# A change to a kernel

A Trainium2 kernel in Tile. Each change is traced through the code before it is run; then its result is given, and at the end why.

## The inputs

From the reference program:

~~~python
D_MODEL = 1024
BATCH = 1
SEQ = 512
DEPTH = 2
DEC_BATCH = 8
DEC_SEQ = 1
PAST_LEN = 4096
PAGE_SIZE = 128
N_AB = (DEPTH + 1) // 2
N_C = DEPTH // 2
D_S5 = D_MODEL // 2
S5_GROUP = 16
S5_GROUPS = D_S5 // S5_GROUP
S5_STATE = 64
D_HG = D_MODEL // 2
HG_DK = 128
HG_HEADS = D_HG // HG_DK
HG_DV = D_HG // HG_HEADS
HG_CHUNK = 16
D_AB_IN = D_S5 + 4 * D_HG
D_CONF = D_MODEL
CONF_W = 31
N_MEM = 256
X_HEADS = 4
X_HEAD_DIM = D_MODEL // X_HEADS
D_FF = ((8 * D_MODEL // 3 + 127) // 128) * 128
FFN_W = 3
EPS = 1e-6
N_NORMS = 7
NG_MIX_PRE, NG_MIX_POST, NG_X_PRE, NG_X_POST, NG_FFN_PRE, NG_FFN_POST, NG_MEM = range(N_NORMS)
kernel_name = 'hybrid_s5_hgrn2_conformer_decoder_step'
~~~

The reference program's inputs, by name, type and shape:

~~~text
x_prompt: float32 [1, 512, 1024]
x_sample: float32 [8, 1, 1024]
cache_mem_k: float32 [2, 8, 256, 4, 256]
cache_mem_v: float32 [2, 8, 256, 4, 256]
state_s5_re: float32 [1, 8, 32, 64]
state_s5_im: float32 [1, 8, 32, 64]
state_hgrn: float32 [1, 8, 4, 128, 128]
state_conf: float32 [1, 8, 30, 1024]
state_ffn: float32 [2, 8, 2, 2816]
mem_prompt: float32 [1, 256, 1024]
norm_gains: float32 [2, 7, 1024]
w_ab_in: float32 [1, 1024, 2560]
w_ab_out: float32 [1, 1024, 1024]
s5_lambda_re: float32 [1, 32, 64]
s5_lambda_im: float32 [1, 32, 64]
s5_b_re: float32 [1, 32, 64, 16]
s5_b_im: float32 [1, 32, 64, 16]
s5_c_re: float32 [1, 32, 16, 64]
s5_c_im: float32 [1, 32, 16, 64]
s5_d: float32 [1, 512]
s5_log_dt: float32 [1, 32]
s5_w_glu: float32 [1, 512, 512]
s5_b_glu: float32 [1, 512]
hg_lb_logits: float32 [1, 512]
hg_gnorm: float32 [1, 512]
w_conf_in: float32 [1, 1024, 2048]
conf_dw: float32 [1, 31, 1024]
conf_dw_b: float32 [1, 1024]
conf_ln_g: float32 [1, 1024]
conf_ln_b: float32 [1, 1024]
w_conf_out: float32 [1, 1024, 1024]
w_xq: float32 [2, 1024, 1024]
w_xk: float32 [2, 1024, 1024]
w_xv: float32 [2, 1024, 1024]
w_xo: float32 [2, 1024, 1024]
w_ffn_in: float32 [2, 1024, 5632]
ffn_dw: float32 [2, 3, 2816]
ffn_dw_b: float32 [2, 2816]
w_ffn_out: float32 [2, 2816, 1024]
~~~

## The kernel

This version passes the check below. Parts that the changes do not touch are left out, as marked.

~~~python
import math
from contextlib import ExitStack
import numpy as np
import concourse.bass as bass
import concourse.tile as tile
from concourse import mybir
F32 = mybir.dt.float32
F32R = mybir.dt.float32r
I32 = mybir.dt.int32
AF = mybir.ActivationFunctionType
ALU = mybir.AluOpType
AX = mybir.AxisListType
PSUM = bass.MemoryType.PSUM
DRAM = bass.MemoryType.DRAM
P = 128
D = 1024
KC = D // P
LP = 512
NB = 8
NT = LP + NB
HALVES = ((256, 0, 256), (512, 256, 264))
HMAX = 264
TAIL = 3
FTAIL = 5
VP = (4, 1, 1)
RQ = (0,)
RF = ()
RC = ()
CUT0 = (2, 1)
CUTC = (2, 1)
CUTQ = (0, 1)
CUTF = (2, 1)
GW = (10, 11, 12, 13, 14)
HGRN = (('t', 0), ('L', (0, 1, 2, 3)), 0, ('L', (0, 1, 2, 3)), ('s', 0), ('t', 1), ('q', 0), 1, ('L', (0, 1, 2, 3)), ('s', 1), 2, ('q', 1), ('L', (0, 1, 2, 3)), ('t', 2), ('s', 2), ('q', 2), ('L', (0, 1, 2, 3)), ('L', (0, 1, 2, 3)), ('M',), ('o', 0), ('t', 3), ('L', (0, 1, 2, 3)), ('s', 3), ('q', 3), ('K', 0), 3, ('V', 0), ('K', 1), ('K', 2), ('V', 1), ('o', 2), ('N', 0), ('N', 1), 4, ('K', 3), ('V', 2), 5, ('V', 3), ('N', 2), ('N', 3), ('R',))
MEMN = (-1, -1, -1, -1)
MEMG = ((0, 1, 2, 3), ())
CPAIR = (1, 3)
NE = "VG"
LG = ((0, 0, 0), (0, 0, 0), (0, 1, 1))
POOL_TAPS = {1: 31, 4: 31, 6: 15}
CSTEP = 13
FILL = (4, 7)
NSOP = 7
START = (0, (0, 2, 0), 1, (2, 2, 0), (4, 4, 0), 2, (0, 4, 1), (4, 4, 1))
CVP = (0, 1, 0, 1, 0, 1, 0, 1, 0, 1, 0, 1, 0, 0, 0, 1)
SAFTER = ((), (), (), (0, 1), (2, 3), (4,), (5,), (6,))
ATT = 'p0 p1 s7 t0 m0 p2 t1 b0 b1 v0 b2 b3 p3 t2 b4 b5 t3 b6 b7 f0 v1'
DIRECT1 = 4
POOL_X = (3, 6, 7)
NPART = 6
DEPTH = 2
NM = 256
XH = 4
NFF = 22
QUARTERS = ((0, 6), (6, 12), (12, 17), (17, 22))
CW = 31
EPS = 1e-6
NG = 32
# ... lines 59 to 62 left out
HH = 4
G_MIX_PRE, G_MIX_POST, G_X_PRE, G_X_POST, G_FFN_PRE, G_FFN_POST, G_MEM = range(7)
_col = [0]
def _cols(n):
    a = _col[0]
    _col[0] += n
    return a
PC_G = _cols(DEPTH * 7 * KC)
PC_D = _cols(4)
PC_BG = _cols(4)
PC_LB = _cols(4)
PC_GN = _cols(4)
PC_CW = _cols(CW * KC)
PC_CB = _cols(KC)
PC_LG = _cols(KC)
PC_LNB = _cols(KC)
PC_FW = _cols(DEPTH * 3 * NFF)
PC_FB = _cols(DEPTH * NFF)
NPAR = _col[0]
_col[0] = 0
S_LR, S_LI, S_DT = _cols(16), _cols(16), _cols(16)
S_BR, S_BI, S_CR, S_CI = _cols(256), _cols(256), _cols(256), _cols(256)
S_H0 = _cols(256)
NS5P = _col[0]
NCONST = 256 + 128 + 8 + 1 + 8 + 8 + 1
NSLAB = 21
def trunk(ctx, tc, I, O, dbg=None):
    nc = tc.nc
    V, A, G, T = nc.vector, nc.scalar, nc.gpsimd, nc.tensor
    const = ctx.enter_context(tc.tile_pool(name="const", bufs=1))
    xres = ctx.enter_context(tc.tile_pool(name="xres", bufs=1))
    slabs = ctx.enter_context(tc.tile_pool(name="slabs", bufs=NSLAB))
    wpool = ctx.enter_context(tc.tile_pool(name="wpool", bufs=3))
    small = ctx.enter_context(tc.tile_pool(name="small", bufs=4))
    psA = ctx.enter_context(tc.tile_pool(name="psA", bufs=3, space=PSUM))
    psB = ctx.enter_context(tc.tile_pool(name="psB", bufs=2, space=PSUM))
    def slab(name, dt=F32, n=NT):
        return slabs.tile([P, n], dt, tag="slab", name=name)
    def halves(t):
        return [t[:, c0:c0 + m] for _, c0, m in HALVES]
    def xslab(name, hv):
        return slabs.tile([P, HMAX], F32R, tag="xn", name=name, bufs=32)[:, :HALVES[hv][2]]
    def pa(name):
        return psA.tile([P, 1024], F32, tag="pa", name=name)
    def pb(name):
        return psB.tile([P, 512], F32, tag="pb", name=name)
    def act(out, in_, f, **kw):
        A.activation(out, in_, f, **kw)
    def preload(f, src):
        t = small.tile([P, 1], F32, tag="tab", name="tab", bufs=1)
        act(t, src[:, 0:1], f, scale=0.0, bias=eps)
    def tt(e, out, a, b, op):
        e.tensor_tensor(out, a, b, op=op)
    def stt(out, in0, s, in1, op0, op1):
        V.scalar_tensor_tensor(out, in0, s, in1, op0=op0, op1=op1)
    def ts(e, out, in0, s1, s2, op0, op1=None):
        if op1 is None:
            e.tensor_scalar(out, in0, s1, None, op0=op0)
        else:
            e.tensor_scalar(out, in0, s1, s2, op0=op0, op1=op1)
    MUL, ADD, SUB = ALU.mult, ALU.add, ALU.subtract
    def f32(t):
        return t.bitcast(F32)
    par = const.tile([P, NPAR], F32, name="par")
    cst = const.tile([P, NCONST], F32, name="cst")
# ... lines 128 to 135 left out
    xt = xres.tile([P, KC, NT], F32, name="x")
    x = [xt[:, c] for c in range(KC)]
    def gain(l, kind, c):
        a = PC_G + (l * 7 + kind) * KC + c
        return par[:, a:a + 1]
    def pcol(base, c):
        return par[:, base + c:base + c + 1]
    def raw_w(src, nk=KC, n=P):
        raw = wpool.tile([P, nk, n], F32, tag="wraw", name="wraw", bufs=3)
        nc.sync.dma_start(raw, src)
        return raw
    def load_w(src, lo_eng=None, nk=KC, n=P, pool=None):
        raw = wpool.tile([P, nk, n], F32, tag="wraw", name="wraw", bufs=3)
        nc.sync.dma_start(raw, src)
        hi, lo = [], []
        step = nk if pool else (nk + 1) // 2
        for k0 in range(0, nk, step):
            m = min(step, nk - k0)
            if pool:
                h, w = (pool.tile([P, m, n], F32R, tag=t, name=t, bufs=FTAIL) for t in ("twh", "twl"))
            else:
                h = wpool.tile([P, m, n], F32R, tag="whi", name="whi", bufs=6)
                w = wpool.tile([P, m, n], F32R, tag="wlo", name="wlo", bufs=6)
            act(h, raw[:, k0:k0 + m], AF.Copy)
            tt(lo_eng or V, w, raw[:, k0:k0 + m], f32(h), SUB)
            hi += [h[:, k] for k in range(m)]
            lo += [w[:, k] for k in range(m)]
        return hi, lo
    def mm(ps, w, acts, hvs=(0, 1), last=True, first=True):
        wh, wl = w
        n = len(acts)
        for k, (hi, lo) in enumerate(acts):
            for i, (a, b) in enumerate(((wh, hi), (wh, lo), (wl, hi))):
                for hv in hvs:
                    o, _, m = HALVES[hv]
                    T.matmul(ps[:, o:o + m], a[k], b[hv],
                             start=first and k == 0 and i == 0,
                             stop=last and k == n - 1 and i == 2)
        return ps[:, 256:256 + NT]
    def project_first(acts, ws, raw=(), nrm=None, cut=0):
        pss = [pa("pf") for _ in ws]
        if nrm is not None:
            nrm.gather()
        for part in (slice(0, 2), slice(2, None)):
            for hv in range(2):
                for k in range(len(acts)):
                    for ps, w in list(zip(pss, ws))[part]:
                        mm(ps, (w[0][k:k + 1], w[1][k:k + 1]), acts[k:k + 1], (hv,),
                           first=k == 0, last=k == len(acts) - 1)
                if nrm is not None and (part.start or 0, hv) == cut:
                    nrm.finish()
        out = [ps[:, 256:256 + NT] for ps in pss]
        for i in raw:
            t = slab("raw")
            act(t, out[i], AF.Copy)
            out[i] = t
        return out
    def column_sums(accs, hv, issued=None):
        m = HALVES[hv][2]
        b = pb("pcs")
        for i, a in enumerate(accs):
            ins = T.matmul(b[:, :m], ones, a, start=i == 0, stop=i == len(accs) - 1)
        if issued is not None:
            issued.append(ins.ins if hasattr(ins, "ins") else ins)
        return b[:, :m]
    def rstd(accs, n, hv, y, s_, issued=None):
        y, s_ = halves(y)[hv], halves(s_)[hv]
        rstd_of(column_sums(accs, hv, issued), n, y, s_)
    def rstd_of(ps, n, y, s_):
        act(y, ps, AF.Abs_reciprocal_sqrt, scale=1.0 / n, bias=eps)
        act(s_, y, AF.Square, scale=math.sqrt(0.5 / n))
        stt(s_, ps, n * EPS, s_, ADD, MUL)
        V.scalar_tensor_tensor(y, s_, 1.5, y, op0=SUB, op1=MUL, reverse0=True)
    class Sum:
        def __init__(self, n, engines=(G,), direct=1):
            self.n, self.engines, self.direct = n, engines, direct
            self.i, self.accs = [0, 0], [{}, {}]
# ... lines 213 to 227 left out
        def parts(self, hv):
            return [halves(a)[hv] for a in self.accs[hv].values()]
    def half_split(src, g, name, hv, lo_eng=None):
        hi, lo = xslab(name + "h", hv), xslab(name + "l", hv)
        if g is None:
            act(hi, src, AF.Copy)
            tt(lo_eng or V, lo, src, f32(hi), SUB)
        else:
            act(hi, src, AF.Copy, scale=g)
            stt(lo, src, g, f32(hi), MUL, SUB)
        return hi, lo
    def split(src, g, name, lo_eng=None):
        a, b = [half_split(halves(src)[hv], g, name, hv, lo_eng) for hv in range(2)]
        return [a[0], b[0]], [a[1], b[1]]
    class Norm:
        def __init__(self, l, kind):
            self.l, self.kind = l, kind
            self.xs = [([None, None], [None, None]) for _ in range(KC)]
            self.sum = Sum(KC, tuple({'V': V, 'G': G}[c] for c in NE), 0)
            self.sq = [None] * KC
        def piece(self, c, hv):
            hi, lo = half_split(halves(x[c])[hv], gain(self.l, self.kind, c), "xn", hv)
            self.xs[c][0][hv], self.xs[c][1][hv] = hi, lo
        def squares(self, c, hv):
            if self.sq[c] is None:
                self.sq[c] = slab("sq")
            act(halves(self.sq[c])[hv], halves(x[c])[hv], AF.Square)
            self.sum.add(self.sq[c], (hv,))
        def gather(self):
            for hv in range(2):
                for c in range(KC):
                    self.squares(c, hv)
        def finish(self):
            self.r, s_ = slab("rstd"), slab("rs")
            for hv in range(2):
                rstd(self.sum.parts(hv), D, hv, self.r, s_)
    def out_proj(w_of, acts, l, kind, nxt, first=(), part=None, also={}):
        s = Sum(KC)
        part = part or {}
        ys = [part[n] if n in part else slab("y") for n in range(KC)]
        def load(n):
            if n in part:
                return load_w(w_of(n)[:, 4:8], nk=4)
            return load_w(w_of(n))
        def evac(n, ps, sq, y, sl):
            if n in part:
                tt(V, y[:, sl], y[:, sl], ps[:, sl], ADD)
                act(sq[:, sl], y[:, sl], AF.Square)
            else:
                act(y[:, sl], ps[:, sl], AF.Copy)
                act(sq[:, sl], ps[:, sl], AF.Square)
        def inputs(n):
            return acts[4:8] if n in part else acts
# ... lines 281 to 303 left out
        def __init__(self, gains, l=None, kind=None, loads=()):
            self.nrm = None if l is None else Norm(l, kind)
            self.loads, self.gains = loads, gains
            self.rp = self.rs = None
# ... lines 308 to 319 left out
            def ordered(f, *args):
                with tc.issue_after(last[0]) if last[0] is not None else ExitStack():
                    i = f(*args)
                last[0] = i.ins if hasattr(i, "ins") else i
            def scaled(c):
                ordered(V.scalar_tensor_tensor, ys[c][:, cs], ys[c][:, cs], self.gains[c], r, MUL, MUL)
            def added(c):
                ordered(lambda: V.tensor_tensor(x[c][:, cs], x[c][:, cs], ys[c][:, cs], op=ADD))
                self.follow(c, hv, cs)
# ... lines 329 to 342 left out
        def follow(self, c, hv, cs):
            if self.nrm is not None:
                self.nrm.piece(c, hv)
            else:
                nc.sync.dma_start(O["yT"][:, c, cs], x[c][:, cs])
    def mixer0(nxt):
        nc.sync.dma_start(par[:, :PC_D], I["par"][:, :PC_D])
        wu = []
        def load_x(c, n, hv):
            _, c0, m = HALVES[hv]
            nc.sync.dma_start(xt[:, c:c + n, c0:c0 + m], I["xT"][:, c:c + n, c0:c0 + m])
# ... lines 354 to 360 left out
        nrm = Norm(0, G_MIX_PRE)
        xs = nrm.xs
        for hv in range(2):
            for c in range(KC):
                nrm.piece(c, hv)
        def perm(ap):
            return ap.rearrange("p (s k) -> p k s", s=TS5)
        def nat(ap):
            return ap.rearrange("p (k s) -> p k s", s=TS5)
        ya = [None] * 4
        yb = [None] * 4
        with ExitStack() as es:
            s5 = es.enter_context(tc.tile_pool(name="s5", bufs=1))
            dram = es.enter_context(tc.tile_pool(name="s5d", bufs=1, space=DRAM))
            us = []
            ud = dram.tile([512, LP], F32, name="ud")
            uds = dram.tile([512, NB], F32, name="uds")
            yd = dram.tile([512, LP], F32, name="yd")
            yds = dram.tile([512, NB], F32, name="yds")
            kd = dram.tile([2, 16, 16, 256], F32, name="kd")
            def in_u(ps):
                u = slab("u")
                tt(V, perm(u[:, :LP])[:, 0:32, :], nat(ps[:, 0:256]), nat(r[:, 0:256]), MUL)
                tt(V, perm(u[:, :LP])[:, 32:64, :], nat(ps[:, 256:512]), nat(r[:, 256:512]), MUL)
                tt(V, u[:, LP:], ps[:, 512:520], r[:, LP:], MUL)
                f0 = len(us) * P
                nc.sync.dma_start(ud[f0:f0 + P, :], u[:, :LP])
                nc.sync.dma_start(uds[f0:f0 + P, :], u[:, LP:])
                us.append(u)
            sp = s5.tile([P, NS5P], F32, name="sp")
            nc.sync.dma_start(sp, I["s5p"])
            PW = s5.tile([P, 2, 9, 16], F32, name="PW")
            PA = s5.tile([P, 2, 9, 16], F32, name="PA")
            PR = s5.tile([P, 2, 16, 8], F32, name="PR")
            PO = s5.tile([P, 2, 16, 8], F32, name="PO")
            Ut = s5.tile([P, NG, U5], F32, name="U")
            BB = s5.tile([P, 2, 16, 16], F32, name="BB")
            pt_ = [s5.tile([P, 16], F32, name=f"pt{i}") for i in range(8)]
            cm1 = s5.tile([P, 4, 16], F32, name="cm1")
            cm2 = s5.tile([P, 4, 16], F32, name="cm2")
            def cmul(e, o_r, o_i, a_r, a_i, b_r, b_i, t1, t2):
                tt(e, t1, a_r, b_r, MUL)
                tt(e, t2, a_i, b_i, MUL)
                tt(e, o_r, t1, t2, SUB)
                tt(e, t1, a_r, b_i, MUL)
                tt(e, t2, a_i, b_r, MUL)
                tt(e, o_i, t1, t2, ADD)
            def powers(W):
                for n in (1, 2, 4):
                    bc = [W[:, i, n, :][:, None, :].to_broadcast([P, n, 16]) for i in range(2)]
                    cmul(V, W[:, 0, n + 1:2 * n + 1, :], W[:, 1, n + 1:2 * n + 1, :],
                         W[:, 0, 1:n + 1, :], W[:, 1, 1:n + 1, :], bc[0], bc[1],
                         cm1[:, :n, :], cm2[:, :n, :])
            ei_ = s5.tile([P, 16], I32, name="expi")
# ... lines 415 to 427 left out
            def s5_powers():
# ... lines 429 to 472 left out
                def v(o):
                    return sp[:, o:o + 256].rearrange("p (j c) -> p j c", c=16)
                b1 = s5.tile([P, 16, 16], F32, tag="sop", name="b1", bufs=NSOP)
                b2 = s5.tile([P, 16, 16], F32, tag="sop", name="b2", bufs=NSOP)
# ... lines 477 to 485 left out
            def sop(shape, name):
                return s5.tile(shape, F32, tag="sop", name=name, bufs=NSOP)
            xf = xt.rearrange("p c n -> p (c n)")
            TPt = [xf[:, h * 2048:(h + 1) * 2048].rearrange("p (g c t) -> p g c t", g=16, c=16)
                   for h in range(2)]
            c_r, c_n = (sp[:, o:o + 256].rearrange("p (j c) -> p j c", c=16) for o in (S_CR, S_CI))
            def s5_ops(hf):
                js = slice(hf * 8, hf * 8 + 8)
                X = [sop([P, 8, 16, 8], f"X{i}") for i in range(2)]
                full = [P, 8, 16, 8]
                pr = [PR[:, i, js, :][:, :, None, :].to_broadcast(full) for i in range(2)]
                bb = [BB[:, i, js, :][:, :, :, None].to_broadcast(full) for i in range(2)]
                t = sop([P, 8, 16, 8], "tX")
                tt(V, X[0], pr[0], bb[0], MUL)
                tt(V, t, pr[1], bb[1], MUL)
                tt(V, X[0], X[0], t, SUB)
                tt(V, X[1], pr[0], bb[1], MUL)
                tt(V, t, pr[1], bb[0], MUL)
                tt(V, X[1], X[1], t, ADD)
                M = [sop([P, 8, P], f"M{i}") for i in range(2)]
                for i in range(2):
                    ps = pa("pM")
                    for j in range(8):
                        T.transpose(ps[:, j * P:(j + 1) * P], X[i][:, j].rearrange("p c s -> p (c s)"), ident)
                    act(M[i].rearrange("p j n -> p (j n)"), ps, AF.Copy)
                pk = pa("pK")
                for j in range(8):
                    for g2 in range(2):
                        gp = slice(g2 * 64, g2 * 64 + 64)
                        o = g2 * 512 + j * 16
                        for i in range(2):
                            T.matmul(pk[:, o:o + 16], X[i][gp, j].rearrange("p c s -> p (c s)"),
                                     (c_r, c_n)[i][gp, hf * 8 + j], start=i == 0, stop=i == 1)
                KT = s5.tile([P, 256], F32, tag="KT", name="KT", bufs=1)
                act(KT.rearrange("p (j g c) -> p g j c", g=2, c=16),
                    pk.rearrange("p (g n) -> p g n", g=2)[:, :, :128].rearrange("p g (j c) -> p g j c", c=16), AF.Copy)
                nc.scalar.dma_start(kd[hf, :, 0:8, :], KT)
                return M
            def s5_zero():
                z = slab("kz")
                G.memset(z[:112, :256], 0.0)
                for hf in range(2):
                    nc.sync.dma_start(kd[hf, :, 8:15, :], z[:112, :256])
            def s5_toeplitz(hf):
                for q in range(2):
                    raw = sop([P, 4, 256], "kts")
                    k0 = kd[hf]
                    src = bass.AP(k0.tensor, k0.offset + q * 1024, [[4096, 16], [256, 8], [1, 1024]])
                    nc.sync.dma_start(raw.rearrange("p t n -> p (t n)"), src)
                    act(TPt[hf][:, :, :, q * 4:q * 4 + 4], raw.rearrange("p t (g c) -> p g c t", c=16), AF.Copy)
            def s5_E(hf):
                js = slice(hf * 8, hf * 8 + 8)
                full = [P, 8, 16, 8]
                po = [PO[:, i, js, :][:, :, None, :].to_broadcast(full) for i in range(2)]
                cr, cn = (c[:, js][:, :, :, None].to_broadcast(full) for c in (c_r, c_n))
                E = [sop(full, f"E{i}") for i in range(2)]
                t = sop(full, "tE")
                tt(V, E[0], cr, po[0], MUL)
                tt(V, t, cn, po[1], MUL)
                tt(V, E[0], E[0], t, ADD)
                tt(V, E[1], cn, po[0], MUL)
                tt(V, t, cr, po[1], MUL)
                tt(V, E[1], E[1], t, SUB)
                return E
            Us = {}
            def s5_u(hf):
                gs = slice(hf * 16, hf * 16 + 16)
                rows = slice(hf * 256, hf * 256 + 256)
                nc.sync.dma_start(Ut[:, gs, NB:NB + NK5],
                                  ud[rows].rearrange("(g c) (s k) -> (c s) g k", c=16, s=TS5))
                samp = uds[rows].rearrange("(g c) b -> c g b", c=16)
                nc.sync.dma_start(Ut[7:P:8, gs, 0:NB], samp)
                nc.sync.dma_start(Ut[0:P:8, gs, NB + NK5:U5], samp)
                for g in range(16):
                    Us[hf, g] = Ut[:, hf * 16 + g]
            W = s5.tile([P, 2, 8, 128], F32, name="W")
            Ws = s5.tile([P, 2, 16, NB], F32, name="Ws")
            def s5_inputs(hf, M):
                for i in range(2):
                    ps = pa("pS")
                    pv = ps.rearrange("p (b n) -> p b n", b=2)[:, :, :4 * H5].rearrange(
                        "p b (j n) -> p b j n", n=H5)
                    for j in range(8):
                        for g2 in range(2):
                            T.matmul(pv[g2 * 64:g2 * 64 + 64, j // 4, j % 4, :],
                                     M[i][:, j, g2 * 64:g2 * 64 + 64], Us[hf, 2 * j + g2][:, 0:H5],
                                     start=True, stop=True)
                    for b in range(2):
                        j0 = hf * 8 + b * 4
                        dst = W[:, i].rearrange("p q (j b) -> p j b q", b=8)[:, j0:j0 + 4]
                        src = pv[:, b, :, NB:].rearrange("p j (b q) -> p j b q", q=8)
                        if i:
                            V.tensor_copy(dst, src)
                        else:
                            act(dst, src, AF.Copy)
                        act(Ws[:, i, j0:j0 + 4, :], pv[:, b, :, 0:NB], AF.Copy)
            def s5_scan():
                Wv = W.rearrange("p i q (j b) -> p i q j b", b=8)
                f4 = [P, 2, 16, 8]
                f3 = [P, 16, 8]
                a8r = PA[:, 0, 1, :]
                a8i = PA[:, 1, 1, :]
                nai = s5.tile([P, 16], F32, name="nai")
                ts(V, nai, a8i, -1.0, None, MUL)
                t1 = s5.tile([P, 2, 16, 8], F32, name="t1")
                t2 = s5.tile([P, 2, 16, 8], F32, name="t2")
                for q in range(1, 8):
                    hp = Wv[:, :, q - 1]
                    tt(V, t1, hp, a8r[:, None, :, None].to_broadcast(f4), MUL)
                    tt(V, t2[:, 0], hp[:, 1], nai[:, :, None].to_broadcast(f3), MUL)
                    tt(V, t2[:, 1], hp[:, 0], a8i[:, :, None].to_broadcast(f3), MUL)
                    tt(V, t1, t1, Wv[:, :, q], ADD)
                    tt(V, Wv[:, :, q], t1, t2, ADD)
                B = s5.tile([P, 2, 9, 16], F32, name="Bs")
                G.memset(B[:, :, 0, :], 0.0)
                V.tensor_copy(B[:, :, 1, :], Wv[:, :, 7, :, 0])
                b8r, b8i = PA[:, 0, 8, :], PA[:, 1, 8, :]
                nbi = s5.tile([P, 16], F32, name="nbi")
                ts(V, nbi, b8i, -1.0, None, MUL)
                for b in range(1, 8):
                    hp = B[:, :, b, :]
                    tt(V, t1[:, :, :, 0], hp, b8r[:, None, :].to_broadcast([P, 2, 16]), MUL)
                    tt(V, t2[:, 0, :, 0], hp[:, 1], nbi, MUL)
                    tt(V, t2[:, 1, :, 0], hp[:, 0], b8i, MUL)
                    tt(V, t1[:, :, :, 0], t1[:, :, :, 0], Wv[:, :, 7, :, b], ADD)
                    tt(V, B[:, :, b + 1, :], t1[:, :, :, 0], t2[:, :, :, 0], ADD)
                nc.sync.dma_start(O["p_s5"], B[:, :, 8, :])
                f7 = [P, 7, 8, 8]
                Hsts = []
                for hf in range(2):
                    js = slice(hf * 8, hf * 8 + 8)
                    Hs = sop([P, 2, 8, H5], "Hs")
                    Hv = Hs[:, :, :, :NK5].rearrange("p i j (b q) -> p i q j b", q=8)
                    Bv = [B[:, i, 0:8, js].rearrange("p b j -> p j b")[:, None].to_broadcast(f7) for i in range(2)]
                    Pv = [PA[:, i, 1:8, js][:, :, :, None].to_broadcast(f7) for i in range(2)]
                    h0 = sp[:, S_H0:S_H0 + 256].rearrange("p (i j b) -> p i j b", i=2, b=NB)[:, :, js, :]
                    act(Hs[:, :, :, NK5:], h0, AF.Copy)
                    for i in range(2):
                        act(Hv[:, i, 0], B[:, i, 0:8, js].rearrange("p b j -> p j b"), AF.Copy)
                        m = sop([P, 2, 7, 8, 8], f"m{i}")
                        tt(V, m[:, 0], Pv[0], Bv[i], MUL)
                        tt(V, m[:, 1], Pv[1], Bv[1 - i], MUL)
                        tt(V, m[:, 0], m[:, 0], m[:, 1], ADD if i else SUB)
                        tt(V, Hv[:, i, 1:8], m[:, 0], Wv[:, i, 0:7, js], ADD)
                    Hsts.append(Hs)
                return Hsts, t1, t2
            def s5_state(t1, t2):
                h0 = sp[:, S_H0:S_H0 + 256].rearrange("p (i j b) -> p i j b", i=2, b=NB)
                a1 = [PW[:, i, 1, :][:, :, None].to_broadcast([P, 16, 8]) for i in range(2)]
                sh = s5.tile([P, 2, 16, NB], F32, name="shs")
                cmul(V, sh[:, 0], sh[:, 1], h0[:, 0], h0[:, 1], a1[0], a1[1], t1[:, 0], t1[:, 1])
                tt(V, sh, sh, Ws, ADD)
                nc.sync.dma_start(O["s_s5"], sh)
            def s5_emit(hf, Hs, E):
                Y = sop([P, 16, H5], "Y")
                for gq in range(2):
                    ps = pa("pY")
                    pv = ps.rearrange("p (b n) -> p b n", b=2)[:, :, :4 * H5].rearrange(
                        "p b (g n) -> p b g n", n=H5)
                    for g4 in range(4):
                        j = gq * 4 + g4
                        for i in range(2):
                            for g2 in range(2):
                                gp = slice(g2 * 64, g2 * 64 + 64)
                                T.matmul(pv[:, g2, g4, :], E[i][gp, j].rearrange("p c t -> p (c t)"),
                                         Hs[gp, i, j, :], start=i == 0, stop=False)
                        for g2 in range(2):
                            g = 2 * j + g2
                            T.matmul(pv[:, g2, g4, :], TPt[hf][:, g].rearrange("p c t -> p (c t)"), Us[hf, g][:, NB:U5],
                                     start=False, stop=True)
                    for b in range(2):
                        act(Y[:, gq * 8 + b:gq * 8 + 8:2, :], pv[:, b], AF.Copy)
                rows = slice(hf * 256, hf * 256 + 256)
                nc.sync.dma_start(yd[rows].rearrange("(g c) (t k) -> (c t) g k", c=16, t=TS5), Y[:, :, 0:NK5])
                nc.sync.dma_start(yds[rows].rearrange("(g c) b -> c g b", c=16), Y[7:P:8, :, NK5:H5])
            zs = []
            def s5_out(c):
                y = sop([P, NT], "y5")
                u = us[c]
                nc.sync.dma_start(y[:, :LP], yd[c * P:(c + 1) * P, :])
                nc.sync.dma_start(y[:, LP:], yds[c * P:(c + 1) * P, :])
                us_, ys_ = (v[:, :LP].rearrange("p (s k) -> p s k", s=TS5) for v in (u, y))
                stt(us_, us_, pcol(PC_D, c), ys_[:, ::-1, :], MUL, ADD)
                stt(u[:, LP:], u[:, LP:], pcol(PC_D, c), y[:, LP:], MUL, ADD)
                act(u, u, AF.Gelu_apprx_tanh)
                zs.append(u)
            zsp = []
            def s5_split(z):
                t = s5.tile([P, 2, NT], F32R, tag="sop", name="zsp", bufs=NSOP)
                act(t[:, 0], z, AF.Copy)
                tt(V, t[:, 1], z, f32(t[:, 0]), SUB)
                zsp.append((halves(t[:, 0]), halves(t[:, 1])))
            def s5_glu(n):
                ps = mm(pa("pg"), load_w(I["w_glu"][n], nk=4), zsp)
                g = zs[n]
                act(ps, ps, AF.Sigmoid, bias=pcol(PC_BG, n))
# ... lines 682 to 694 left out
            lbt = const.tile([P, 4, 4], F32, name="lbt")
            def lower_bound():
                lg = par[:, PC_LB:PC_LB + 4]
                m_, e_, lb, om = (lbt[:, i] for i in range(4))
                ts(V, m_, lg, 1.0, None, MUL)
                tt(V, e_, lg, m_, SUB)
                act(e_, e_, AF.Exp)
                V.reciprocal(m_, e_)
                tt(V, e_, e_, m_, MUL)
                tt(V, lb, e_, e_, SUB)
                ts(V, om, lb, -1.0, 1.0, MUL, ADD)
            hz = {}
            def block(h, i):
                ps = mm(pa("ph"), load_w(I["w_ab_in"][4 + 4 * i + h], G if 4 * h + i in GW else V), xs)
                z = slab(("hq", "hf", "hv", "hg")[i])
                tt(V, z, ps, r, MUL)
                if i == 0:
                    act(z, z, AF.Silu)
                elif i != 2:
                    act(z, z, AF.Sigmoid)
                if i == 1:
                    ts(G, z, z, lbt[:, 3, h:h + 1], lbt[:, 2, h:h + 1], MUL, ADD)
                hz.setdefault(h, {})[i] = z
            todo = [(h, i) for h in range(HH) for i in range(4)]
            def fill(n):
                for _ in range(n):
                    block(*todo.pop(0))
            s5_zero()
            G.memset(Ut[:, :, 0:NB], 0.0)
            G.memset(Ut[:, :, NB + NK5:U5], 0.0)
            ts(G, sp[:, S_CI:S_CI + 256], sp[:, S_CI:S_CI + 256], -1.0, None, MUL)
            pu = project_first(xs, wu, (), nrm, CUT0)
            r = nrm.r
            for n in range(3):
                in_u(pu[n])
            s5_powers()
            lower_bound()
            in_u(mm(pa("pu"), load_w(I["w_ab_in"][3]), xs))
            fill(FILL[0])
            s5_u(0)
            s5_u(1)
            M = []
            for hf in range(2):
                M.append(s5_ops(hf))
                fill(1)
            for hf in range(2):
                s5_inputs(hf, M[hf])
                s5_toeplitz(hf)
            E = [s5_E(hf) for hf in range(2)]
            fill(FILL[1])
            Hsts, t1, t2 = s5_scan()
            for hf in range(2):
                s5_emit(hf, Hsts[hf], E[hf])
            s5_state(t1, t2)
            fill(len(todo))
            for c in range(4):
                s5_out(c)
# ... lines 752 to 755 left out
        with ExitStack() as es:
            hg = es.enter_context(tc.tile_pool(name="hg", bufs=1))
            mk = hg.tile([P, 4, P], I32, name="mk")
            nc.sync.dma_start(mk, I["hmask"])
            def hslab(name):
                return hg.tile([P, LP], F32, tag="hsl", name=name, bufs=14)
            def ch(c):
                return slice(c * P, (c + 1) * P)
            def v4(t):
                return t.rearrange("p (c n) -> p c n", c=4)
            S0, k, vt, Q, att, F, S, ft = {}, {}, {}, {}, {}, {}, {}, {}
            def prepare(h):
                q, f, v, og = (hz[h][i] for i in range(4))
                S0[h] = hg.tile([P, NB, P], F32, tag="S0", name="S0", bufs=2)
                nc.sync.dma_start(S0[h], I["hgS"][:, h])
                k[h] = hg.tile([P, NT], F32, tag="hk", name="hk", bufs=4)
# ... lines 772 to 781 left out
                ft[h] = hg.tile([P, 512], F32, tag="F", name="F", bufs=4)
# ... lines 783 to 785 left out
            def scores(h, ps, qq):
                for c in range(4):
                    T.matmul(ps[:, ch(c)], k[h][:, ch(c)], qq[:, ch(c)], start=True, stop=True)
            sv = {}
            def s_turn(h):
                q, f, v, og = (hz[h][i] for i in range(4))
                pst = pb("pst")
                T.transpose(pst[0:NB, 0:P], v[:, LP:NT], ident)
                T.transpose(pst[0:NB, P:2 * P], k[h][:, LP:NT], ident)
                vs = hg.tile([NB, 2, P], F32, tag="vs", name="vs", bufs=2)
                act(vs.rearrange("b i n -> b (i n)"), pst[0:NB, 0:2 * P], AF.Copy)
                vd = hg.tile([NB, NB, P], F32, tag="vd", name="vd", bufs=1)
                for b in range(NB):
                    act(vd[:, b], vs[:, 0], AF.Copy, scale=bmask[0:NB, b:b + 1])
                sv[h] = vs, vd
            def s_state(h):
                f, (vs, vd) = hz[h][1], sv[h]
                pv = pa("pvs")
                for j in range(2):
                    T.matmul(pv[:, j * 512:j * 512 + 512], vs[:, 1], vd[:, 4 * j:4 * j + 4, :],
                             start=True, stop=True)
                for b in range(NB):
                    stt(S0[h][:, b, :], S0[h][:, b, :], f[:, LP + b:LP + b + 1], pv[:, b * P:(b + 1) * P],
                        MUL, ADD)
                nc.sync.dma_start(O["s_hgrn"][:, h], S0[h])
            def s_query(h):
                if h % 2 == 0:
                    sv["pq"] = pa("phs")
                o = 32 * (h % 2)
                for j in range(2):
                    T.matmul(sv["pq"][o:o + 32, j * 512:j * 512 + 512], hz[h][0][:, NT - 32:NT],
                             S0[h][:, 4 * j:4 * j + 4, :], start=True, stop=True, tile_position=(0, o))
                if h % 2 == 0:
                    return
                m = hg.tile([64, NB, P], F32, tag="vd", name="qd", bufs=1)
                tt(V, m, sv["pq"][0:64].rearrange("p (b n) -> p b n", b=NB),
                   qmask[0:64, :, None].to_broadcast([64, NB, P]), MUL)
                os_ = hg.tile([64, P], F32, tag="vs", name="os", bufs=2)
                V.tensor_reduce(os_, m.rearrange("p b n -> p n b"), axis=AX.X, op=ADD)
                sv["os"] = os_
            def s_out(h):
                pst = pb("pst")
                T.transpose(pst[:, 0:64], sv["os"], ident[0:64, 0:64])
                for i in range(2):
                    act(hz[h + i][0][:, LP:], pst[:, 32 * i + 24:32 * i + 32], AF.Copy)
            def levels(hs):
                fo = 0
                far = {}
                for lev in range(7):
                    hh = 1 << lev
                    nb = LP // (2 * hh)
                    for i, h in enumerate(hs):
                        if lev < 3:
                            ps = pb("pat")
                            scores(h, ps, Q[h])
                        elif lev == 3:
                            if i % 2 == 0:
                                pfar = pa("pfar")
                            far[h] = ps = pfar[:, i % 2 * 512:i % 2 * 512 + 512]
                            scores(h, ps, Q[h])
# ... lines 846 to 864 left out
                    fo += nb
                    yield
            St = {}
            def state(h):
# ... lines 869 to 876 left out
                S = hslab("hS")
# ... lines 878 to 882 left out
            def values(h):
                S = St[h]
# ... lines 885 to 895 left out
            def normed(h):
                o, sq = hz[h][0], St[h]
                rp, rs = slab("rstd"), slab("rs")
                ps = pa("pcs")
                for hv in range(2):
                    oo, _, m = HALVES[hv]
                    T.matmul(ps[:, oo:oo + m], ones, halves(sq)[hv], start=True, stop=True)
                rstd_of(ps[:, 256:256 + NT], P, rp, rs)
                tt(V, o, o, rp, MUL)
                yb[h] = split(o, None, "yb")
            part = {}
            def partial(n):
                ps = mm(pa("pp"), load_w(I["w_ab_out"][n, :, 0:4], nk=4), ya)
                part[n] = hg.tile([P, NT], F32, tag="part", name="part", bufs=NPART)
                act(part[n], ps, AF.Copy)
# ... lines 911 to 937 left out
    def mixer1(bd, nxt, kvp, hs, mem):
        nrm, xs = bd.nrm, bd.nrm.xs
        l = 1
        with ExitStack() as es:
            cf = es.enter_context(tc.tile_pool(name="cf", bufs=1))
            cw = par[:, PC_CW:PC_CW + CW * KC].rearrange("p (c j) -> p c j", j=CW)
            us, cs = [], [None] * KC
            def gate(n, pg, pu):
                tt(V, pg, pg, r, MUL)
                act(pg, pg, AF.Sigmoid)
                u = slab("cu")
                tt(V, u, pu, r, MUL)
                tt(V, u, u, pg, MUL)
                nc.sync.dma_start(O["p_conf"][:, n, :], u[:, LP - (CW - 1):LP])
                nc.sync.dma_start(O["s_conf"][:, n, CW - 2, :], u[:, LP:])
                us.append(u)
            def tap(n, d):
                return cw[:, n, CW - 1 - d:CW - d]
            def conv(n):
                u, np_ = us[n], POOL_TAPS.get(n, 0)
                c = cs[n] = cf.tile([P, NT], F32, tag="cc", name="cc", bufs=KC)
# ... lines 959 to 967 left out
                for d in range(cut + 1, CW):
                    t = cf.tile([P, LP], F32, tag="ct", name="ct", bufs=3)
# ... lines 970 to 985 left out
            def chain(ns):
                for n in ns:
                    yield from conv(n)
# ... lines 989 to 1011 left out
            def v_part():
                with tc.issue_after(last[-1]) if last else ExitStack():
                    next(vp)
# ... lines 1015 to 1044 left out
    def mem_load(i):
        mt = slab("mt", n=512)
        nc.sync.dma_start(mt.rearrange("p (c n) -> p c n", c=2), I["memT"][:, 2 * i:2 * i + 2, :])
        return mt
    def mem_norm():
        mts = [mem_load(i) for i in range(4)]
        acc = slab("macc", n=512)
        act(acc, mts[0], AF.Square)
        for mt in mts[1:]:
            sq = slab("msq", n=512)
            act(sq, mt, AF.Square)
            tt(G, acc, acc, sq, ADD)
        tt(V, acc[:, :NM], acc[:, :NM], acc[:, NM:], ADD)
        return mts, acc
    def mem_rstd(acc):
        pm = pb("pms")
        T.matmul(pm[:, :NM], ones, acc[:, :NM], start=True, stop=True)
        y, s_ = slab("mr", n=NM), slab("ms", n=NM)
        act(y, pm[:, :NM], AF.Abs_reciprocal_sqrt, scale=1.0 / D, bias=eps)
        act(s_, y, AF.Square, scale=math.sqrt(0.5 / D))
        stt(s_, pm[:, :NM], D * EPS, s_, ADD, MUL)
        ms = const.tile([P, NM], F32, name="mrs")
        V.scalar_tensor_tensor(ms, s_, 1.5, y, op0=SUB, op1=MUL, reverse0=True)
        mrs.append(ms)
    def mem_piece(l, i, mt, out, pool=None):
        c = 2 * i
        m2 = mt.rearrange("p (c n) -> p c n", c=2)
        tt(G if i in MEMG[l] else V, m2, m2, mrs[0][:, None, :].to_broadcast([P, 2, NM]), MUL)
        if l == 1:
            m = pool.tile([P, 2 * NM], F32, tag=f"mem{i}", name="mem").rearrange("p (j n) -> p j n", j=2)
# ... lines 1075 to 1084 left out
    def mem_split(l, pool):
        out = []
        for i in range(4):
            mem_piece(l, i, mem_load(i), out, pool)
        return out
    def memory_k(l, m, kvp):
        Kh, Kl = (kvp.tile([P, KC, NM], F32R, tag=t, name=t) for t in ("Kh", "Kl"))
# ... lines 1092 to 1115 left out
    def memory_v(l, m, kvp, out):
        out += [kvp.tile([P, 2, D], F32R, tag=t, name=t) for t in ("Vh", "Vl")]
# ... lines 1118 to 1144 left out
    def attention(bd, l, kv, ap, nxt, spare=None):
        nrm, xs = bd.nrm, bd.nrm.xs
# ... lines 1147 to 1149 left out
        def own(i):
            return (spare or ap).tile([P, 2 * NM], F32, tag=f"mem{i}", name=f"own{i}")
        qms = [t[:, j * NM:(j + 1) * NM] for t in (own(0), own(1)) for j in range(2)]
        qt = ap.tile([P, KC, NB], F32, name="qt")
        for qm in qms:
            G.memset(qm, 0.0)
        def query(n, ps):
            q = slab("q")
            tt(V, q, ps, r, MUL)
            qh, ql = slab("qh", F32R), slab("ql", F32R)
            act(qh, q, AF.Copy)
            tt(V, ql, q, f32(qh), SUB)
            qs.append((qh, ql))
            if n == KC - 3:
                preload(AF.Exp, q)
            G.tensor_copy(qt[:, n], q[:, LP:])
        def s_scores(n):
# ... lines 1167 to 1172 left out
            for bq in range(2):
                ck = ap.tile([P, 4, NM], F32, tag="ck", name="ck", bufs=2)
# ... lines 1175 to 1179 left out
        def s_softmax():
            ps = pss[0][:, :NM]
            st = small.tile([P, 4], F32, tag="sst", name="sst")
            V.tensor_reduce(st[:, 0:1], ps, axis=AX.X, op=ALU.max)
            ts(V, st[:, 1:2], st[:, 0:1], -1.0 / 16, None, MUL)
            p = ap.tile([P, NM], F32, tag="sp", name="sp")
# ... lines 1186 to 1205 left out
        def s_values(b, pms, pso):
            for mt_ in range(2):
                if CVP[2 * b + mt_]:
                    cv = ap.tile([P, D], F32, tag="ck", name="cv", bufs=2)
                else:
                    cv = wpool.tile([P, D], F32, tag="wraw", name="cv", bufs=3)
                nc.sync.dma_start(cv, I["cV"][l, b, mt_ * P:mt_ * P + P, :])
                for h in range(XH):
                    T.matmul(pso[32 * h:32 * h + 32, :NM], pms[b // 4][mt_][:, h, b % 4 * 32:b % 4 * 32 + 32],
                             cv[:, h * NM:(h + 1) * NM], start=b == 0 and mt_ == 0, stop=b == NB - 1 and mt_ == 1,
                             tile_position=(0, 32 * h))
        def s_finish(pso):
            o = ap.tile([P, NM], F32, tag="sp", name="so")
            act(o, pso[:, :NM], AF.Copy)
            pt = pb("psot")
            for dc in range(2):
                T.transpose(pt[:, dc * P:dc * P + P], o[:, dc * P:dc * P + P], ident)
            for h in range(XH):
                for dc in range(2):
                    src = pt[:, dc * P + 32 * h:dc * P + 32 * h + NB]
                    hi, lo = (t[2 * h + dc][1][:, 256:] for t in (oh, ol))
                    act(hi, src, AF.Copy)
                    tt(V, lo, src, f32(hi), SUB)
        def p_scores(lt):
# ... lines 1230 to 1237 left out
            st = small.tile([P, 16], F32, tag="pst", name="pst")
            V.tensor_reduce(st[:, 0:4], ps.rearrange("p (h m) -> p h m", h=XH), axis=AX.X, op=ALU.max)
            ts(V, st[:, 4:8], st[:, 0:4], -1.0 / 16, None, MUL)
            p = ap.tile([P, XH, NM], F32, tag="pp", name="pp", bufs=2)
# ... lines 1242 to 1247 left out
        def p_turn(p, PTh, PTl, half):
            pt = pa("ppt")
            for h in range(XH):
                for mt_ in range(2):
                    o = (h * 2 + mt_) * P
                    T.transpose(pt[:, o:o + P], p[:, h, mt_ * P:mt_ * P + P], ident)
            dst = slice(half * P, half * P + P)
            pv = pt.rearrange("p (a n) -> p a n", n=P)
            act(PTh[:, :, dst], pv, AF.Copy)
            tt(V, PTl[:, :, dst], pv, f32(PTh[:, :, dst]), SUB)
# ... lines 1258 to 1283 left out
        PT = [[ap.tile([P, 8, 256], F32R, tag=f"PT{i}", name=f"PT{i}") for i in range(2)] for _ in range(2)]
# ... lines 1285 to 1303 left out
    def conv_history(pool, hs):
        cw = par[:, PC_CW:PC_CW + CW * KC].rearrange("p (c j) -> p c j", j=CW)
        for c in (slice(0, 4), slice(4, 8)):
            hist = pool.tile([P, 4, CW - 1, NB], F32, tag="chist", name="chist")
            nc.sync.dma_start(hist, I["stc"][:, c])
            nc.sync.dma_start(O["s_conf"][:, c, 0:CW - 2, :], hist[:, :, 1:, :])
            tt(G, hist, hist, cw[:, c, 0:CW - 1, None].to_broadcast([P, 4, CW - 1, NB]), MUL)
            V.tensor_reduce(hs[:, c], hist.rearrange("p c j b -> p c b j"), axis=AX.X, op=ADD)
    def ffn(bd, l, groups, extra, nxt, also=None):
        nrm, xs = bd.nrm, bd.nrm.xs
        with ExitStack() as es:
            fp = es.enter_context(tc.tile_pool(name="ffn", bufs=1))
            st = fp.tile([P, 2, NFF, NB], F32, name="fst")
            nc.sync.dma_start(st, I["stf"][:, l])
            nc.sync.dma_start(O["s_ffn0"][:, l], st[:, 1])
            hist = fp.tile([P, NFF, NB], F32, name="fhist")
            h2 = fp.tile([P, NFF, NB], F32, name="fh2")
            fw = par[:, PC_FW + l * 66:PC_FW + (l + 1) * 66].rearrange("p (j f) -> p j f", j=3)
            def hist_ops():
                tt(G, hist, st[:, 0], fw[:, 0, :, None].to_broadcast([P, NFF, NB]), MUL)
                tt(G, h2, st[:, 1], fw[:, 1, :, None].to_broadcast([P, NFF, NB]), MUL)
                tt(G, hist, hist, h2, ADD)
            ftail = fp.tile([P, NFF, 10], F32, name="ftail")
# ... lines 1327 to 1329 left out
            def branch(f, pa_, pb_):
# ... lines 1331 to 1341 left out
                hi = fp.tile([P, NT], F32R, tag="h", name="hhi", bufs=extra)
                lo = fp.tile([P, NT], F32R, tag="h", name="hlo", bufs=extra)
# ... lines 1344 to 1370 left out
                def evac(n, ps, sq, y, sl):
                    tt(V, y[:, sl], y[:, sl], ps[:, sl], ADD)
                    act(sq[:, sl], y[:, sl], AF.Square)
# ... lines 1374 to 1380 left out
    def q_loads(l):
        return [lambda n=n: load_w(I["w_xq"][l, n], G if LG[1][n] else V) for n in range(3)]
    def ffn_loads(l):
        return [lambda n=n, e=e: load_w(I["w_ffn_in"][l, n], G if e else V) for n, e in zip((0, NFF, 1), LG[2])]
    def gains(l, kind):
        return [gain(l, kind, n) for n in range(KC)]
# ... lines 1387 to 1389 left out
    with tc.tile_pool(name="kv0", bufs=1) as kvp, tc.tile_pool(name="attn0", bufs=1) as ap:
        kv = memory_k(0, mem, kvp), []
        for _ in memory_v(0, mem, kvp, kv[1]):
# ... lines 1393 to 1395 left out
    with tc.tile_pool(name="chs", bufs=1) as hp:
        chs = hp.tile([P, KC, NB], F32, name="chs")
        mem = []
        def ahead(pool):
            conv_history(pool, chs)
            mem.extend(mem_split(1, hp))
# ... lines 1402 to 1404 left out
        with tc.tile_pool(name="kv1", bufs=1) as kvp:
            kv = mixer1(b3, b4, kvp, chs, mem)
            with tc.tile_pool(name="attn1", bufs=1) as ap:
                attention(b4, 1, kv, ap, b5, hp)
    ffn(b5, 1, QUARTERS, 15, Boundary(gains(1, G_FFN_POST)))
def _blocks(w):
    k, n = w.shape
    return np.ascontiguousarray(w.reshape(k // P, P, n // P, P).transpose(2, 1, 0, 3))
def _pack(a):
    return a.reshape(-1, P).T
# ... lines 1415 to 1426 left out
    def gp(a):
        return a.reshape((16, P) + a.shape[2:])
    lr, li = gp(f["s5_lambda_re"][0]).T, gp(f["s5_lambda_im"][0]).T
    ldt = gp(np.broadcast_to(f["s5_log_dt"][0][:, None], (NG, 64))).T
    def bp(a):
        return gp(a).transpose(1, 0, 2).reshape(P, 256)
    cr, ci = f["s5_c_re"][0].transpose(0, 2, 1), f["s5_c_im"][0].transpose(0, 2, 1)
    def hp(a):
        return gp(a.transpose(1, 2, 0)).transpose(1, 0, 2).reshape(P, P)
# ... lines 1436 to 1468 left out
_OUTS = {
# ... lines 1470 to 1474 left out
def _build(nc, arrays, dbg=None):
    I = {k: nc.dram_tensor(k, v.shape, mybir.dt.from_np(v.dtype), kind="ExternalInput").ap()
         for k, v in arrays.items()}
    O = {k: nc.dram_tensor("o_" + k, s, F32, kind="ExternalOutput").ap() for k, s in _OUTS.items()}
    with tile.TileContext(nc, schedule_with_timeline_sim=True) as tc, ExitStack() as ctx:
        trunk(ctx, tc, I, O, dbg)
# ... lines 1481 to 1497 left out
def kernel(**inputs):
    import concourse.bacc as bacc
    from concourse.bass_utils import run_bass_kernel_spmd
    nc = bacc.Bacc("TRN2", target_bir_lowering=False, num_devices=1)
    arrays = _inputs(inputs)
    _build(nc, arrays)
    r = run_bass_kernel_spmd(nc, [arrays], core_ids=[0])
    return _results({k: r.results[0]["o_" + k] for k in _OUTS})
~~~

## The check

Each version is built for the chip and then run in the instruction-level simulator with its race detector on. The run must end, and the outputs must be finite and agree with the reference within bounds. A version can fail by a data race, a semaphore race, a deadlock, NaN or inf, wrong values, a read of memory that it has not written, or a refusal by the build. The simulator fills memory that was never written with NaN and refuses most reads of bytes that still belong to an earlier tile. Tile gives a tile its slot at its first write; tiles of one tag take their slots in the order in which the code first writes them, while other ready work may be reordered; a deadlock over slots is found when the kernel is built.

## Change 1, to the kernel above

~~~diff
--- before.py
+++ after.py
@@ -30,7 +30,7 @@
 CUTC = (2, 1)
 CUTQ = (0, 1)
 CUTF = (2, 1)
-GW = (10, 11, 12, 13, 14)
+GW = ()
 HGRN = (('t', 0), ('L', (0, 1, 2, 3)), 0, ('L', (0, 1, 2, 3)), ('s', 0), ('t', 1), ('q', 0), 1, ('L', (0, 1, 2, 3)), ('s', 1), 2, ('q', 1), ('L', (0, 1, 2, 3)), ('t', 2), ('s', 2), ('q', 2), ('L', (0, 1, 2, 3)), ('L', (0, 1, 2, 3)), ('M',), ('o', 0), ('t', 3), ('L', (0, 1, 2, 3)), ('s', 3), ('q', 3), ('K', 0), 3, ('V', 0), ('K', 1), ('K', 2), ('V', 1), ('o', 2), ('N', 0), ('N', 1), 4, ('K', 3), ('V', 2), 5, ('V', 3), ('N', 2), ('N', 3), ('R',))
 MEMN = (-1, -1, -1, -1)
 MEMG = ((0, 1, 2, 3), ())
@@ -39,7 +39,7 @@
 LG = ((0, 0, 0), (0, 0, 0), (0, 1, 1))
 POOL_TAPS = {1: 31, 4: 31, 6: 15}
 CSTEP = 13
-FILL = (4, 7)
+FILL = (4, 4, 4)
 NSOP = 7
 START = (0, (0, 2, 0), 1, (2, 2, 0), (4, 4, 0), 2, (0, 4, 1), (4, 4, 1))
 CVP = (0, 1, 0, 1, 0, 1, 0, 1, 0, 1, 0, 1, 0, 0, 0, 1)
@@ -636,7 +636,7 @@
                 cmul(V, sh[:, 0], sh[:, 1], h0[:, 0], h0[:, 1], a1[0], a1[1], t1[:, 0], t1[:, 1])
                 tt(V, sh, sh, Ws, ADD)
                 nc.sync.dma_start(O["s_s5"], sh)
-            def s5_emit(hf, Hs, E):
+            def s5_emit(hf, Hs, E, other):
                 Y = sop([P, 16, H5], "Y")
                 for gq in range(2):
                     ps = pa("pY")
@@ -653,6 +653,8 @@
                             g = 2 * j + g2
                             T.matmul(pv[:, g2, g4, :], TPt[hf][:, g].rearrange("p c t -> p (c t)"), Us[hf, g][:, NB:U5],
                                      start=False, stop=True)
+                        for _ in range(FILL[2] // 2):
+                            next(other)
                     for b in range(2):
                         act(Y[:, gq * 8 + b:gq * 8 + 8:2, :], pv[:, b], AF.Copy)
                 rows = slice(hf * 256, hf * 256 + 256)
@@ -705,9 +707,16 @@
                 ts(V, om, lb, -1.0, 1.0, MUL, ADD)
             hz = {}
             def block(h, i):
-                ps = mm(pa("ph"), load_w(I["w_ab_in"][4 + 4 * i + h], G if 4 * h + i in GW else V), xs)
+                for _ in steps(h, i):
+                    pass
+            def steps(h, i):
+                (wh, wl), ps = load_w(I["w_ab_in"][4 + 4 * i + h], G if 4 * h + i in GW else V), pa("ph")
+                for k, a in enumerate(xs):
+                    mm(ps, ([wh[k]], [wl[k]]), [a], first=k == 0, last=k == KC - 1)
+                    if k < KC - 1:
+                        yield
                 z = slab(("hq", "hf", "hv", "hg")[i])
-                tt(V, z, ps, r, MUL)
+                tt(V, z, ps[:, :NT], r, MUL)
                 if i == 0:
                     act(z, z, AF.Silu)
                 elif i != 2:
@@ -715,6 +724,7 @@
                 if i == 1:
                     ts(G, z, z, lbt[:, 3, h:h + 1], lbt[:, 2, h:h + 1], MUL, ADD)
                 hz.setdefault(h, {})[i] = z
+                yield
             todo = [(h, i) for h in range(HH) for i in range(4)]
             def fill(n):
                 for _ in range(n):
@@ -739,12 +749,14 @@
                 fill(1)
             for hf in range(2):
                 s5_inputs(hf, M[hf])
-                s5_toeplitz(hf)
             E = [s5_E(hf) for hf in range(2)]
             fill(FILL[1])
             Hsts, t1, t2 = s5_scan()
             for hf in range(2):
-                s5_emit(hf, Hsts[hf], E[hf])
+                s5_toeplitz(hf)
+            mixed = (s for h, i in [todo.pop(0) for _ in range(FILL[2])] for s in steps(h, i))
+            for hf in range(2):
+                s5_emit(hf, Hsts[hf], E[hf], mixed)
             s5_state(t1, t2)
             fill(len(todo))
             for c in range(4):
~~~

### Trace

1. The diff, hunk by hunk.
 - `GW = ()`: the low-part subtraction in a block's `load_w` moves from G to V for five blocks. Tags `wraw`, `whi`, `wlo`.
 - `FILL = (4, 4, 4)`: the second fill shrinks and a third count appears.
 - `s5_emit(hf, Hs, E, other)`: new parameter, and `FILL[2] // 2` calls of `next(other)` inside the g4 loop. Touches `pa` slots and the TensorE order.
 - `block` is rewritten over a generator `steps`: `load_w`, `pa("ph")`, `mm` per K tile, then the evacuation `tt(V, z, ps[:, :NT], r, MUL)`. Touches `ph` columns, `slab`, `hz`.
 - Final `yield` added after `hz` is set.
 - `s5_toeplitz` moves from after each `s5_inputs` to after `s5_scan`; `mixed` is built from four popped blocks. Touches tag `sop`, `kd`, `TPt`.

2. `GW`. The expression `G if 4 * h + i in GW else V` now gives V every time. `tt(V, w, raw[...], f32(h), SUB)` has SBUF operands only, both inputs start at partition 0, and V already performs this form in the blocks outside GW. Legal, and it changes no values.

3. Counts of blocks. `todo` holds 4 × 4 = 16. `fill(FILL[0])` takes 4, leaving 12. Two `fill(1)` leave 10. `fill(FILL[1])` takes 4, leaving 6. The list inside `mixed` pops 4, leaving 2, and `fill(len(todo))` takes those. The list is the outermost iterable of the generator expression, so its pops happen when `mixed` is made, before the last fill.

4. Counts of steps. Question: does `next(other)` run out, or leave a block half done? `steps` yields after k = 0..6, which is 7, and once more at its end, so 8 per block and 32 for four blocks. `s5_emit` calls it 2 per g4, 4 g4 per gq, 2 gq per hf, 2 hf: 2 × 4 × 2 × 2 = 32. Each gq consumes exactly one block, and the eighth `next` runs the k = 7 matmuls, the evacuation and the `hz` write before it yields. No StopIteration, and nothing is left open. The `block` path exhausts the generator with its `for`.

5. Accumulation flags in `steps`. Each call is `mm(ps, ([wh[k]], [wl[k]]), [a], first=k == 0, last=k == KC - 1)`. Inside, n = 1 and the local k = 0.
 - Outer k = 0: start at i = 0 for both halves.
 - Outer k = 3: start False, stop False.
 - Outer k = 7: stop at i = 2.
 `HALVES` gives o = 256, m = 256 and o = 512, m = 264. With 512 fp32 per bank, the first half lies in bank 0 of the tile and the second in bank 1, so the two starts clear different banks. The Trainium skill's PSUM page says a starting matmul clears the bits of its whole 2 KiB bank only, and `pY` is another tile in other banks, so the interleaving with `pY` does not disturb either group.

6. `pa` slots. At most one `pY` and one `ph` are open during a gq: two of three. `ph` of one gq is evacuated at its eighth step, after its matmuls; the evacuation needs only `r` and a slab. No cycle appears here.

7. The `sop` tag with 7 slots in the new order. After `s5_inputs` for both halves, the M tiles are released. E[0] and E[1] take 4 in all, with `tE` passing through. In `s5_scan`: Hs (5), m0, m1 in turn (6 or 7), Hs of hf 1 (6), m0, m1 in turn in the seventh slot. Then the four `kts` tiles run through the one remaining slot, each freed by its `act` into `TPt`. `Y` for hf 0 takes that slot; after it the E and Hs tiles of hf 0 are free for the next. First writes match this order, so no wait closes a loop.

8. The moved `s5_toeplitz`. It reads `kd`, written by `nc.scalar.dma_start(kd[hf, :, 0:8, :], KT)` and the zero DMA, both still earlier in the code. It writes `TPt`, first read in `s5_emit`, which is still later. Both tracked by Tile.

9. The evacuation. Old code: `ps = mm(pa("ph"), ...)`, and `mm` ends in `return ps[:, 256:256 + NT]`, so the old `ps` was already the window 256..775. New code: `(wh, wl), ps = load_w(...), pa("ph")` binds `ps` to the whole [P, 1024] tile, and the return value of each `mm` call is dropped. Then `tt(V, z, ps[:, :NT], r, MUL)` reads columns 0..519. Question: who writes columns 0..255 of this tile?

10. Writers of `ph`: only the `T.matmul(ps[:, o:o + m], ...)` in `mm`, with o = 256 and 512. They cover 256..511 and 512..775. No memset, no other writer, and the tile is local to `steps`. Columns 0..255 of the `ph` tile have no writer under that name. Columns 520..775 are never read. So the evacuation reads 256 columns that belong to no write of this tile, and the remaining 264 are shifted by 256 tokens.

11. What lies in those bytes at the first block. `fill(FILL[0])` runs after `project_first` and the fourth `in_u`. Their `pa` tiles `pf` and `pu` are also written through `mm`, at 256..775 only; `pM`, which writes all 1024 columns, comes later in `s5_ops`. Whether the left-out `s5_powers` or later-coded work writes a full `pa` tile earlier cannot be read. Either way the bytes are unwritten, or they belong to an earlier tile of the slot. The simulator rejects the latter, and the former is a read of memory never written.

12. Does the same happen in the `mixed` blocks? Yes, the same line serves them; but the first block in `fill(4)` meets it first.

13. Weighing. Counts, flags, slots and the moved `s5_toeplitz` all hold. The certain fault, on every schedule, is `ps[:, :NT]` reading columns 0..255 of a tile written only in 256..775. NaN downstream and shifted values would only be consequences of that read. The forecast is that the version will stop at a read of unwritten or foreign PSUM bytes in the first block.

Verdict before the run: it reads memory that it has not written, or goes out of bounds (chance of passing: 2 in 100).

### Result

The version read memory that it had not written, or went out of bounds.

~~~text
RuntimeError: Attempt to read data for psum tensor ph_661 (id: 7) accessed memory that's partially uninitialized
~~~

## Why change 1 failed

Another version passed the same check. Against the failing version (the hunks that bear on the fault; 7 others are left out):

~~~diff
--- before.py
+++ after.py
@@ -716,7 +716,7 @@
                     if k < KC - 1:
                         yield
                 z = slab(("hq", "hf", "hv", "hg")[i])
-                tt(V, z, ps[:, :NT], r, MUL)
+                tt(V, z, ps[:, 256:256 + NT], r, MUL)
                 if i == 0:
                     act(z, z, AF.Silu)
                 elif i != 2:
~~~

The fault is the column window of the block evacuation. `(wh, wl), ps = load_w(...), pa("ph")` binds `ps` to the whole [P, 1024] tile, and the windowed view that `mm` returns (`ps[:, 256:256 + NT]`) is dropped. `mm` writes only `ps[:, o:o + m]`, with o = 256, m = 256 and o = 512, m = 264, so columns 256 to 775.

`tt(V, z, ps[:, :NT], r, MUL)` reads columns 0 to 519. Of these, 256 to 519 are written and 0 to 255 have no writer in this tile, which matches the message's "partially uninitialized" for `ph_661`. That this is the first block of `fill(FILL[0])` is likely; the message does not say which block.

The rule is the checker's refusal to read unwritten PSUM, shown by the message; the ranges come from the code. The kernel before the change was protected because its `ps` was the return value of `mm`, already the right window.

The repair reads `ps[:, 256:256 + NT]`, the written range exactly, which cures the fault. On a chip (not run) the old read would give wrong numbers: columns 0 to 255 hold whatever was there before (the Trainium skill's PSUM page says that nothing resets the data within a process, and that the first kernel in a fresh one reads 0.0), and the other 264 outputs are displaced by 256 columns.

The trace in hindsight. The forecast was right. Steps 9 and 10 decided it: the dropped return value, the read of columns 0 to 519, and writes at 256 to 775 only. The recounts hold: 8 steps per block, 32 `next` calls, 2 blocks left for the last fill, 264 displaced columns. Step 11 left open, because `s5_powers` is left out, whether the bytes were never written or belonged to an earlier tile; the message's "uninitialized" settles it as unwritten.

To carry over. When a helper that returns a windowed view is split into steps and its return value is dropped, recompute the window the reader uses against the columns the helper writes in the raw tile.
